# A change to a kernel

A Trainium2 kernel in Tile. Each change is traced through the code before it is run; then its result is given, and at the end why.

## The inputs

From the reference program:

~~~python
D_MODEL = 1024
BATCH = 1
SEQ = 1024
DEPTH = 2
HEAD_DIM = 64
ROPE_THETA = 10000.0
Q_BLOCK = 128
NORM_EPS = 1e-6
NEG_INF = -1e30
BIG = 1e30
NSA_HEADS = 8
NSA_GROUPS = 2
NSA_HPG = NSA_HEADS // NSA_GROUPS
CMP_BLOCK = 32
CMP_STRIDE = 16
SEL_BLOCK = 64
SEL_TOPK = 16
WINDOW = 512
NSA_Q_CHUNK = 64
DIFF_HEADS = 4
DIFF_VDIM = 2 * HEAD_DIM
SB_HEADS = D_MODEL // HEAD_DIM
SB_WIDTH = SB_HEADS * HEAD_DIM
FFN_HIDDEN = -(-(8 * D_MODEL) // (3 * 256)) * 256
NSA_Q_W = NSA_HEADS * HEAD_DIM
NSA_KV_W = NSA_GROUPS * HEAD_DIM
NSA_GATE_W = 3 * NSA_HEADS
DIFF_QK_W = DIFF_HEADS * 2 * HEAD_DIM
DIFF_V_W = DIFF_HEADS * DIFF_VDIM
EVEN_SIZES = (NSA_Q_W, NSA_KV_W, NSA_KV_W, NSA_KV_W, NSA_KV_W, NSA_KV_W, NSA_KV_W,
              NSA_GATE_W, DIFF_QK_W, DIFF_QK_W, DIFF_V_W)
EVEN_IN = sum(EVEN_SIZES)
EVEN_OUT = NSA_HEADS * HEAD_DIM + DIFF_HEADS * DIFF_VDIM
N_EVEN = (DEPTH + 1) // 2
N_ODD = DEPTH // 2
kernel_name = "nsa_diff_stickbreaking_hybrid"
def setup_inputs(seed: int = 0) -> dict:
    key = jax.random.key(seed)
    ks = jax.random.split(key, 24)
    d = D_MODEL
    return {
        "x": _nrm(ks[0], (BATCH, SEQ, d), 1.0),
        "norm_mix": 1.0 + _nrm(ks[1], (DEPTH, d), 0.02),
        "norm_ffn": 1.0 + _nrm(ks[2], (DEPTH, d), 0.02),
        "norm_final": 1.0 + _nrm(ks[3], (d,), 0.02),
        "even_w_in": _nrm(ks[4], (N_EVEN, d, EVEN_IN), d ** -0.5),
        "even_w_out": _nrm(ks[5], (N_EVEN, EVEN_OUT, d), EVEN_OUT ** -0.5),
        "cmp_pos_k": _nrm(ks[6], (N_EVEN, CMP_BLOCK, HEAD_DIM), 0.3),
        "cmp_w_k": _nrm(ks[7], (N_EVEN, CMP_BLOCK * HEAD_DIM, HEAD_DIM), (CMP_BLOCK * HEAD_DIM) ** -0.5),
        "cmp_pos_v": _nrm(ks[8], (N_EVEN, CMP_BLOCK, HEAD_DIM), 0.3),
        "cmp_w_v": _nrm(ks[9], (N_EVEN, CMP_BLOCK * HEAD_DIM, HEAD_DIM), (CMP_BLOCK * HEAD_DIM) ** -0.5),
        "diff_lq1": _nrm(ks[10], (N_EVEN, HEAD_DIM), 0.1),
        "diff_lk1": _nrm(ks[11], (N_EVEN, HEAD_DIM), 0.1),
        "diff_lq2": _nrm(ks[12], (N_EVEN, HEAD_DIM), 0.1),
        "diff_lk2": _nrm(ks[13], (N_EVEN, HEAD_DIM), 0.1),
        "diff_subln": 1.0 + _nrm(ks[14], (N_EVEN, DIFF_VDIM), 0.02),
        "odd_w_in": _nrm(ks[15], (N_ODD, d, 3 * SB_WIDTH), d ** -0.5),
        "odd_w_out": _nrm(ks[16], (N_ODD, SB_WIDTH, d), SB_WIDTH ** -0.5),
        "ffn_w_gate": _nrm(ks[17], (DEPTH, d, FFN_HIDDEN), d ** -0.5),
        "ffn_w_up": _nrm(ks[18], (DEPTH, d, FFN_HIDDEN), d ** -0.5),
        "ffn_w_down": _nrm(ks[19], (DEPTH, FFN_HIDDEN, d), FFN_HIDDEN ** -0.5),
    }
def setup_inputs(seed=0):
    import zlib
    import numpy as np
    out = dict(_drawn_inputs(seed))
    spreads = {}
    factors = {'norm_ffn': 3.044,
     'norm_final': 3.002,
     'cmp_pos_k': 8.0,
     'diff_lq1': 8.0,
     'diff_subln': 4.751}
    for name, (base, spread) in spreads.items():
        noise = np.random.default_rng([zlib.crc32(name.encode()), seed]).standard_normal(out[name].shape)
        drawn = base * np.exp(spread * noise) if base else spread * noise
        out[name] = __import__('jax').numpy.asarray(drawn.astype(out[name].dtype))
    for name, factor in factors.items():
        out[name] = (out[name] * factor).astype(out[name].dtype)
    return out
~~~

## The kernel

This version passes the check below.

~~~python
import math
from contextlib import ExitStack
import numpy as np
import concourse.bass as bass
import concourse.tile as tile
from concourse import mybir
from concourse.masks import make_identity
from concourse._compat import with_exitstack
F32 = mybir.dt.float32
F32R = mybir.dt.float32r
BF16 = mybir.dt.bfloat16
AF = mybir.ActivationFunctionType
ALU = mybir.AluOpType
AX = mybir.AxisListType
PSUM = bass.MemoryType.PSUM
DRAM = bass.MemoryType.DRAM
S = 1024
D = 1024
NT = S // 128
KT = D // 128
FH = 2816
HT = FH // 128
EPS = 1e-6
NEG = -1e30
LAM_INIT = 0.8 - 0.6 * math.exp(-0.3 * 0)
SCALE = 64 ** -0.5
NQ0, KC0, VC0, KS0, VS0, KW0, VW0, GL0, DQ0, DK0, DV0 = (
    0, 512, 640, 768, 896, 1024, 1152, 1280, 1304, 1816, 2328)
@with_exitstack
def trunk(ctx: ExitStack, tc: tile.TileContext, x, norm_mix, norm_ffn, norm_final,
          even_w_in, even_w_out, cmp_pos_k, cmp_w_k, cmp_pos_v, cmp_w_v,
          diff_lq1, diff_lk1, diff_lq2, diff_lk2, diff_subln,
          odd_w_in, odd_w_out, ffn_w_gate, ffn_w_up, ffn_w_down, rope_tab, out):
    nc = tc.nc
    x_d = x[0]
    out_d = out[0]
    cp = ctx.enter_context(tc.tile_pool(name="cp", bufs=1))
    hp = ctx.enter_context(tc.tile_pool(name="hp", bufs=1))
    wp = ctx.enter_context(tc.tile_pool(name="wp", bufs=3))
    ps = ctx.enter_context(tc.tile_pool(name="ps", bufs=2, space=PSUM))
    dp = ctx.enter_context(tc.tile_pool(name="dp", bufs=1, space=DRAM))
    def pool(name, bufs):
        return tc.tile_pool(name=name, bufs=bufs, reuse_waits="tile")
    def ps_s(name):
        return ps.tile([128, 2, 512], F32, name=name, tag="s", bufs=2)
    def ps_t(name):
        return ps.tile([128, 512], F32, name=name, tag="t", bufs=2)
    def ps_o(name):
        return ps.tile([128, 512], F32, name=name, tag="o", bufs=1)
    def ps_pj(name):
        return ps.tile([128, 512], F32, name=name, tag="pj", bufs=1)
    ident = cp.tile([128, 128], F32, name="ident")
    make_identity(nc, ident)
    ident_r = cp.tile([128, 128], F32R, name="ident_r")
    nc.vector.tensor_copy(ident_r, ident)
    ident_b = cp.tile([128, 128], BF16, name="ident_b")
    nc.vector.tensor_copy(ident_b, ident)
    zero = cp.tile([128, 128], F32, name="zero")
    nc.vector.memset(zero, 0.0)
    def mask_tile(name, pattern, base, cmul, op, shape):
        m = cp.tile(shape, BF16, name=name)
        nc.gpsimd.memset(m, 0.0)
        nc.gpsimd.affine_select(m, m, pattern=pattern, compare_op=op, fill=NEG,
                                base=base, channel_multiplier=cmul)
        return m
    m_causal = mask_tile("m_causal", [[-1, 128]], 0, 1, ALU.is_ge, [128, 128])
    m_strict = mask_tile("m_strict", [[-1, 128]], -1, 1, ALU.is_ge, [128, 128])
    m_far = mask_tile("m_far", [[1, 128]], -1, -1, ALU.is_ge, [128, 128])
    def load_w(src, row0, nkt, segs, name, lo_eng=None, wpool=None):
        n = sum(w for _, w in segs)
        kpu = min(nkt, 1024 // n)
        units = []
        for k0 in range(0, nkt, kpu):
            kn = min(kpu, nkt - k0)
            raw = wp.tile([128, 1024], F32, name=f"{name}r{k0}", tag="raw", bufs=2)
            rv = raw[:, :kn * n].rearrange("p (k n) -> p k n", n=n)
            c = 0
            for off, w in segs:
                nc.sync.dma_start(
                    rv[:, :, c:c + w],
                    src[row0 + k0 * 128:row0 + (k0 + kn) * 128, off:off + w]
                    .rearrange("(k p) n -> p k n", p=128))
                c += w
            hi = (wpool or wp).tile([128, 1024], F32R, name=f"{name}h{k0}", tag="whi")
            lo = (wpool or wp).tile([128, 1024], F32R, name=f"{name}l{k0}", tag="wlo")
            nc.gpsimd.tensor_scalar(hi[:, :kn * n], raw[:, :kn * n], 1.0, 1.0,
                                    op0=ALU.mult, op1=ALU.mult)
            (lo_eng or nc.vector).tensor_tensor(lo[:, :kn * n], raw[:, :kn * n],
                                    hi[:, :kn * n].bitcast(F32), op=ALU.subtract)
            units.append((hi, lo))
        def at(kt):
            hi, lo = units[kt // kpu]
            j = (kt % kpu) * n
            return hi[:, j:j + n], lo[:, j:j + n]
        return at
    def mm3(o, a, b, start, stop):
        nc.tensor.matmul(o, a[0], b[0], start=start, stop=False)
        nc.tensor.matmul(o, a[0], b[1], start=False, stop=False)
        nc.tensor.matmul(o, a[1], b[0], start=False, stop=stop)
    def new_h(name):
        return [(hp.tile([128, KT, 512], F32R, name=f"{name}h{f}", tag=f"hTh{f}"),
                 hp.tile([128, KT, 512], F32R, name=f"{name}l{f}", tag=f"hTl{f}"))
                for f in range(2)]
    def h_tok(h, kt, tt):
        hi, lo = h[tt // 4]
        c = (tt % 4) * 128
        return hi[:, kt, c:c + 128], lo[:, kt, c:c + 128]
    def h_half(h, kt, f):
        return h[f][0][:, kt, :], h[f][1][:, kt, :]
    def alt(pf, i):
        return pf[i % len(pf)] if pf else None
    def proj_tok(h, tt, w, n, name, p=None):
        o = ps_pj(name) if p is None else p(name)
        for kt in range(KT):
            mm3(o[:, :n], h_tok(h, kt, tt), w(kt), kt == 0, kt == KT - 1)
        return o
    mhalf = cp.tile([128, 1], F32, name="mhalf")
    nc.vector.memset(mhalf, -0.5)
    def rstd_of(sp, ss, n, name):
        v = sp.tile([128, 1], F32, name=f"{name}v", tag="rsv", bufs=4)
        nc.vector.tensor_scalar(v, ss, 1.0 / n, EPS, op0=ALU.mult, op1=ALU.add)
        r = sp.tile([128, 1], F32, name=f"{name}r", tag="rsr", bufs=4)
        nc.gpsimd.tensor_tensor(r, v, mhalf, op=ALU.pow)
        return r
    def load_gain(sp, row, name):
        g = sp.tile([128, D], F32, name=name, tag="gain", bufs=1)
        nc.sync.dma_start(g, row.partition_broadcast(128))
        return g
    def norm_tile(sp, xt, gain, name):
        y = sp.tile([128, D], F32, name=f"{name}y", tag="ny", bufs=2)
        ss = sp.tile([128, 1], F32, name=f"{name}ss", tag="nss", bufs=4)
        nc.scalar.activation(y, xt, AF.Square, accum_out=ss)
        r = rstd_of(sp, ss, D, name)
        nc.vector.scalar_tensor_tensor(y, xt, r, gain, op0=ALU.mult, op1=ALU.mult)
        return y
    def put_h(h, y, tt, name):
        for b in range(2):
            t = ps_t(f"{name}t{b}")
            tv = t.rearrange("p (k c) -> p k c", c=128)
            for k in range(4):
                nc.tensor.transpose(tv[:, k, :], y[:, (b * 4 + k) * 128:(b * 4 + k + 1) * 128], ident)
            hi, lo = h[tt // 4]
            c = (tt % 4) * 128
            hs = hi[:, b * 4:b * 4 + 4, c:c + 128]
            nc.scalar.copy(hs, tv)
            nc.vector.tensor_tensor(lo[:, b * 4:b * 4 + 4, c:c + 128], tv, hs.bitcast(F32),
                                    op=ALU.subtract)
    def qk(s, qs, kst, k0, nk, masks):
        if nk <= 512:
            banks = [(0, 0, nk)]
        else:
            banks = [(0, 0, nk // 2), (1, nk // 2, nk // 2)]
        for b, off, n in banks:
            here = [(mo - off, m) for mo, m in masks if off <= mo < off + n]
            nn = max(n, 192)
            for i in range(2):
                nc.tensor.matmul(s[:, b, :nn], qs[i], kst[:, k0 + off:k0 + off + nn],
                                 start=i == 0, stop=(i == 1 and not here))
            for i, (mo, m) in enumerate(here):
                nc.tensor.matmul(s[:, b, mo:mo + 128], ident_b, m, start=False,
                                 stop=i == len(here) - 1)
        if nk <= 512:
            return s[:, 0, :nk]
        return s[:, :, :nk // 2]
    def like(p, sv, c0, nk):
        v = p[:, c0:c0 + nk]
        return v if len(sv.shape) == 2 else v.rearrange("p (b n) -> p b n", b=2)
    def softmax(sm, sv, pv, name, clamp=False):
        nmx = sm.tile([128, 1], F32, name=f"{name}m", tag="nmx", bufs=8)
        nc.vector.tensor_reduce(nmx, sv, axis=AX.X if len(sv.shape) == 2 else AX.XY,
                                op=ALU.max, negate=True)
        if clamp:
            nc.vector.tensor_scalar_min(nmx, nmx, 1e29)
        rs = sm.tile([128, 1], F32, name=f"{name}s", tag="rs", bufs=8)
        nc.scalar.activation(pv, sv, AF.Exp, bias=nmx, accum_out=rs)
        if clamp:
            nc.vector.tensor_scalar_max(rs, rs, 1e-30)
        r = sm.tile([128, 1], F32, name=f"{name}r", tag="rr", bufs=8)
        nc.vector.reciprocal(r, rs)
        return rs, r
    def run_segments(segs):
        pend = []
        lags = (0, 1, 2, 3)
        def push(u):
            pend.append(u)
            for st, lag in enumerate(lags):
                if len(pend) > lag and pend[-1 - lag] and pend[-1 - lag][st]:
                    pend[-1 - lag][st]()
        for units, fills in segs:
            work = [g for f in fills for g in [f]]
            n = sum(9 for _ in work)
            taken = 0
            def step():
                while work:
                    try:
                        next(work[0])
                        return True
                    except StopIteration:
                        work.pop(0)
                return False
            for i, u in enumerate(units):
                push(u)
                want = -(-n * (i + 1) // max(1, len(units)))
                while taken < want and step():
                    taken += 1
            while step():
                pass
        for _ in range(max(lags)):
            push(None)
    oT_d = dp.tile([KT, 128, S], F32, name="oT_d")
    def even_attention():
        ap = ctxA.enter_context(pool("ap", 2))
        sm = ctxA.enter_context(pool("smA", 4))
        sub = ap.tile([128, 128], F32, name="sub", bufs=1)
        nlam = ap.tile([128, 1], F32, name="nlam", bufs=1)
        h = new_h("ha")
        with pool("na", 2) as np_:
            gain = load_gain(np_, norm_mix[0], "gainA")
            for tt in range(NT):
                xt = np_.tile([128, D], F32, name=f"xa{tt}", tag="xa", bufs=3)
                nc.sync.dma_start(xt, x_d[tt * 128:(tt + 1) * 128, :])
                put_h(h, norm_tile(np_, xt, gain, f"na{tt}"), tt, f"pa{tt}")
        rope = ap.tile([128, NT, 160], F32, name="rope", bufs=1)
        nc.sync.dma_start(rope, rope_tab.rearrange("(t p) c -> p t c", p=128))
        gates = ap.tile([128, NT, 24], F32, name="gates", bufs=1)
        m_cmp = ap.tile([128, NT, 128], BF16, name="m_cmp", bufs=1)
        nc.gpsimd.memset(m_cmp, 0.0)
        nc.gpsimd.affine_select(m_cmp, m_cmp, pattern=[[128, NT], [-16, 128]],
                                compare_op=ALU.is_ge, fill=NEG, base=-31, channel_multiplier=1)
        w_in = even_w_in[0]
        def rope_on(src, n, tt, dst, name, scaled=False):
            nh = n // 64
            t1 = ap.tile([128, 256], F32, name=f"{name}t1", tag="rt1", bufs=1)
            t2 = ap.tile([128, 256], F32, name=f"{name}t2", tag="rt2", bufs=1)
            cc = rope[:, tt, None, 0:32].to_broadcast([128, 2 * nh, 32])
            ssn = rope[:, tt, None, 96:160] if scaled else rope[:, tt, None, 32:96]
            ssn = ssn.to_broadcast([128, nh, 64])
            t1v = t1[:, :n].rearrange("p (h d) -> p h d", d=32)
            sv = src.rearrange("p (h d) -> p h d", d=32)
            if scaled:
                nc.vector.scalar_tensor_tensor(t1v, sv, SCALE, cc, op0=ALU.mult, op1=ALU.mult)
            else:
                nc.vector.tensor_tensor(t1v, sv, cc, op=ALU.mult)
            nc.vector.tensor_tensor(
                t2[:, :n].rearrange("p (h t d) -> p h t d", t=2, d=32),
                src.rearrange("p (h t d) -> p h t d", t=2, d=32)[:, :, ::-1, :],
                ssn.rearrange("p h (t d) -> p h t d", t=2), op=ALU.mult)
            nc.gpsimd.tensor_tensor(dst, t1[:, :n], t2[:, :n], op=ALU.add)
        def q_chunk(c0, name, done, pf=None):
            w = load_w(w_in, 0, KT, [(c0, 256)], name, nc.gpsimd)
            q = ap.tile([128, NT, 256], F32, name=f"{name}qn", tag="qn", bufs=2)
            done(q)
            for tt in range(NT):
                o = proj_tok(h, tt, w, 256, f"{name}o{tt}", alt(pf, tt))
                rope_on(o[:, :256], 256, tt, q[:, tt, :], f"{name}_{tt}", True)
                yield
        def kv_chunk(segs, name, split_v, done, pf=None):
            w = load_w(w_in, 0, KT, segs, name, nc.gpsimd)
            ks = [ap.tile([128, S], F32R, name=f"{name}k{i}", tag="K", bufs=4) for i in range(2)]
            if split_v:
                vs = [ap.tile([128, NT, 128], F32R, name=f"{name}v{i}", tag="V", bufs=4) for i in range(2)]
            else:
                vs = ap.tile([128, NT, 128], F32, name=f"{name}v", tag="V", bufs=4)
            done((ks, vs))
            khls = []
            def k_stack(tt):
                t = ps_t(f"{name}kt{tt}").bitcast(F32R)
                for i in range(2):
                    nc.tensor.transpose(t[:, i * 128:(i + 1) * 128],
                                        khls[tt][:, i].rearrange("p a d -> p (a d)"), ident_r)
                for i in range(2):
                    nc.scalar.copy(ks[i][:, tt * 128:(tt + 1) * 128], t[:, i * 128:(i + 1) * 128].bitcast(F32))
            for tt in range(NT):
                o = proj_tok(h, tt, w, 256, f"{name}o{tt}", alt(pf, tt))
                kr = ap.tile([128, 128], F32, name=f"{name}kr{tt}", tag="kr")
                rope_on(o[:, :128], 128, tt, kr, f"{name}_{tt}")
                khl = ap.tile([128, 2, 2, 64], F32R, name=f"{name}khl{tt}", tag="khl", bufs=3)
                khls.append(khl)
                kv = kr.rearrange("p (g d) -> p g d", d=64)
                nc.scalar.copy(khl[:, :, 0, :], kv)
                nc.vector.tensor_tensor(khl[:, :, 1, :], kv, khl[:, :, 0, :].bitcast(F32), op=ALU.subtract)
                if split_v:
                    for i in range(2):
                        src = o[:, 128 + i * 64:192 + i * 64]
                        nc.scalar.copy(vs[i][:, tt, 0:64], src)
                        nc.vector.tensor_tensor(vs[i][:, tt, 64:128], src,
                                                vs[i][:, tt, 0:64].bitcast(F32), op=ALU.subtract)
                else:
                    nc.scalar.copy(vs[:, tt, :], o[:, 128:256])
                if tt > 1:
                    k_stack(tt - 2)
                yield
            k_stack(NT - 2)
            k_stack(NT - 1)
            yield
        kcst = ap.tile([128, 2, 192], F32R, name="kcst", bufs=1)
        vcst = ap.tile([128, 2, 128], F32R, name="vcst", bufs=1)
        for g in range(2):
            nc.vector.tensor_copy(kcst[:, g, 64:192], zero)
            nc.vector.tensor_copy(vcst[64:128, g, :], zero[64:128, :])
        def compress():
            with pool("cm", 1) as cm:
                wk = cm.tile([128, 16, 64], F32, name="wk")
                wv = cm.tile([128, 16, 64], F32, name="wv")
                nc.sync.dma_start(wk, cmp_w_k[0].rearrange("(j p) c -> p j c", p=128))
                nc.sync.dma_start(wv, cmp_w_v[0].rearrange("(j p) c -> p j c", p=128))
                pos = cm.tile([16, 2, 128], F32, name="pos")
                nc.sync.dma_start(pos[:, 0, :], cmp_pos_k[0].rearrange("(j o) d -> j (o d)", o=2))
                nc.sync.dma_start(pos[:, 1, :], cmp_pos_v[0].rearrange("(j o) d -> j (o d)", o=2))
                posT = cm.tile([128, 2, 16], F32, name="posT")
                t = ps_t("posp")
                for i in range(2):
                    nc.tensor.transpose(t[:, i * 16:(i + 1) * 16], pos[:, i, :], ident[:16, :16])
                nc.vector.tensor_copy(posT, t[:, :32].rearrange("p (i j) -> p i j", i=2))
                w = load_w(w_in, 0, KT, [(KC0, 256), (GL0, 24)], "cg")
                nat = ap.tile([128, NT, 256], F32, name="cnat", tag="qn", bufs=2)
                for tt in range(NT):
                    o = proj_tok(h, tt, w, 280, f"cgo{tt}", alt((ps_pj, ps_o), tt))
                    rope_on(o[:, :128], 128, tt, nat[:, tt, :128], f"cg_{tt}")
                    nc.scalar.copy(nat[:, tt, 128:], o[:, 128:256])
                    nc.scalar.activation(gates[:, tt, :], o[:, 256:280], AF.Sigmoid)
                lam4 = cm.tile([128, 4, 64], F32, name="lam4", bufs=1)
                for i, a in enumerate((diff_lq1, diff_lk1, diff_lq2, diff_lk2)):
                    nc.sync.dma_start(lam4[:, i, :], a[0].partition_broadcast(128))
                lamp = cm.tile([128, 2, 64], F32, name="lamp", bufs=1)
                nc.vector.tensor_tensor(lamp, lam4[:, 0::2, :], lam4[:, 1::2, :], op=ALU.mult)
                lam2 = cm.tile([128, 2], F32, name="lam2", bufs=1)
                nc.vector.tensor_reduce(lam2, lamp, axis=AX.X, op=ALU.add)
                nc.scalar.activation(lam2, lam2, AF.Exp)
                nc.vector.scalar_tensor_tensor(nlam, lam2[:, 1:2], -LAM_INIT, lam2[:, 0:1],
                                               op0=ALU.add, op1=ALU.subtract)
                nc.sync.dma_start(sub, diff_subln[0].partition_broadcast(128))
                nc.vector.tensor_scalar_mul(sub, sub, 1.0 - LAM_INIT)
                for i, wc in enumerate((wk, wv)):
                    a2 = cm.tile([128, 2, S], F32, name=f"a2{i}", tag="a2")
                    for f in range(2):
                        t = ps_t(f"a2t{i}{f}")
                        for k in range(4):
                            nc.tensor.transpose(t[:, k * 128:(k + 1) * 128],
                                                nat[:, f * 4 + k, i * 128:(i + 1) * 128], ident)
                        for g in range(2):
                            sl = slice(g * 64, (g + 1) * 64)
                            nc.scalar.copy(a2[0:64, g, f * 512:(f + 1) * 512], t[sl, :])
                            c = 1 - f
                            nc.vector.tensor_copy(a2[64:128, g, f * 512 - 1 + c:(f + 1) * 512 - 1], t[sl, c:])
                    xx = cm.tile([128, 16, 2, 64], F32, name=f"xx{i}")
                    nc.vector.memset(xx[:, :, :, 63:64], 0.0)
                    for j in range(16):
                        nc.vector.tensor_scalar_add(
                            xx[:, j, :, 0:63], a2[:, :, 2 * j:2 * j + 16 * 62 + 1:16],
                            posT[:, i, j:j + 1])
                    oc = ps_t(f"cmp{i}")
                    for j in range(16):
                        nc.tensor.matmul(oc[:64, :128], wc[:, j, :],
                                         xx[:, j].rearrange("p g n -> p (g n)"),
                                         start=j == 0, stop=j == 15)
                    ov = oc[:64, :128].rearrange("p (g n) -> p g n", g=2)
                    if i == 0:
                        nc.scalar.copy(kcst[0:64, :, 0:64], ov)
                        nc.vector.tensor_tensor(kcst[64:128, :, 0:64], ov,
                                                kcst[0:64, :, 0:64].bitcast(F32), op=ALU.subtract)
                    else:
                        vt = cm.tile([64, 128], F32, name="vcT")
                        nc.scalar.copy(vt, oc[:64, :128])
                        for g in range(2):
                            t = ps_t(f"vct{g}")
                            nc.tensor.transpose(t[:64, :64], vt[:, g * 64:(g + 1) * 64], ident[:64, :64])
                            nc.scalar.copy(vcst[0:64, g, 0:64], t[:64, :64])
                            nc.vector.tensor_tensor(vcst[0:64, g, 64:128], t[:64, :64],
                                                    vcst[0:64, g, 0:64].bitcast(F32), op=ALU.subtract)
        def q_stack(q, qb, p, name):
            ap = at_
            src = q[:, qb, p * 128:(p + 1) * 128].rearrange("p (h d) -> p h d", d=64)
            src = src[:, :, None, :].to_broadcast([128, 2, 2, 64])
            qh = ap.tile([128, 2, 2, 64], F32R, name=f"{name}qh", tag="qh")
            ql = ap.tile([128, 2, 2, 64], F32R, name=f"{name}ql", tag="ql")
            nc.gpsimd.tensor_scalar(qh, src, 1.0, 1.0, op0=ALU.mult, op1=ALU.mult)
            nc.gpsimd.tensor_tensor(ql, src, qh.bitcast(F32), op=ALU.subtract)
            t = ps_t(f"{name}qt").bitcast(F32R)
            for i in range(2):
                for j, qq in enumerate((qh, ql)):
                    nc.tensor.transpose(t[:, (i * 2 + j) * 128:(i * 2 + j + 1) * 128],
                                        qq[:, i].rearrange("p a d -> p (a d)"), ident_r)
            st = ap.tile([128, 2, 2, 128], F32R, name=f"{name}qs", tag="qs")
            nc.scalar.copy(st, t.bitcast(F32).rearrange("p (i j c) -> p i j c", i=2, j=2))
            return [(st[:, i, 0, :], st[:, i, 1, :]) for i in range(2)]
        def pv2(o, ptiles, blocks, first, last, name):
            ap = at_
            n = len(blocks)
            for b in range(0, n, 2):
                bl = blocks[b:b + 2]
                w = 256 * len(bl)
                t = ps_t(f"{name}pt{b}")
                for j, (c0, _) in enumerate(bl):
                    for i in range(2):
                        nc.tensor.transpose(t[:, (2 * j + i) * 128:(2 * j + i + 1) * 128],
                                            ptiles[i][:, c0:c0 + 128], ident)
                ph = ap.tile([128, 512], F32R, name=f"{name}ph{b}", tag="pth")
                pl = ap.tile([128, 512], F32R, name=f"{name}pl{b}", tag="ptl")
                nc.scalar.copy(ph[:, :w], t[:, :w])
                nc.vector.tensor_tensor(pl[:, :w], t[:, :w], ph[:, :w].bitcast(F32), op=ALU.subtract)
                for j, (_, v) in enumerate(bl):
                    for k, pp in enumerate((ph, pl)):
                        nc.tensor.matmul(o, v, pp[:, j * 256:(j + 1) * 256],
                                         start=first and b + j == 0 and k == 0,
                                         stop=last and b + j == n - 1 and k == 1)
        def nsa_units(g, q, ks, vs, kw, vw):
            ap = at_
            def unit(qb, p, box, sel):
                nm = f"n{g}{qb}{p}" + ("s" if sel else "w")
                kb0 = 0 if sel else max(0, qb - 4)
                nk = (qb - kb0 + 1) * 128
                heads = [g * 4 + 2 * p + i for i in range(2)]
                pts = []
                def s0():
                    if not sel:
                        box["qs"] = q_stack(q(), qb, p, nm)
                def s1():
                    qs = box["qs"]
                    kst = (ks if sel else kw)()
                    for i in range(2):
                        s = ps_s(f"{nm}{i}")
                        masks = [(nk - 128, m_causal)]
                        if not sel and qb >= 4:
                            masks.append((0, m_far))
                        sv = qk(s, qs[i], kst, kb0 * 128, nk, masks)
                        if not sel:
                            c0 = 320 if nk > 512 else 0
                            for j in range(2):
                                nc.tensor.matmul(s[:, 1, c0:c0 + 192], qs[i][j], kcst[:, g, :],
                                                 start=j == 0, stop=False)
                            nc.tensor.matmul(s[:, 1, c0:c0 + 128], ident_b, m_cmp[:, qb, :],
                                             start=False, stop=True)
                        pt = ap.tile([128, S], F32, name=f"{nm}p{i}", tag="P", bufs=6)
                        gi = heads[i] * 3
                        _, r = softmax(sm, sv, like(pt, sv, 0, nk), f"{nm}{i}")
                        gc = gates[:, qb, gi + 1:gi + 2] if sel else gates[:, qb, gi + 2:gi + 3]
                        nc.gpsimd.tensor_scalar(pt[:, :nk], pt[:, :nk], r, gc, op0=ALU.mult, op1=ALU.mult)
                        if not sel:
                            _, rc = softmax(sm, s[:, 1, c0:c0 + 128], pt[:, 640:768], f"{nm}c{i}", clamp=qb == 0)
                            nc.gpsimd.tensor_scalar(pt[:, 640:768], pt[:, 640:768], rc, gates[:, qb, gi:gi + 1],
                                                    op0=ALU.mult, op1=ALU.mult)
                        pts.append(pt)
                def s2():
                    v = (vs if sel else vw)()
                    blocks = [(k * 128, v[:, kb0 + k, :]) for k in range(nk // 128)]
                    if not sel:
                        blocks.append((640, vcst[:, g, :]))
                        box["o"] = ps_o(f"{nm}o")[:, :256]
                    o = box["o"]
                    pv2(o, pts, blocks, not sel, sel, nm)
                    if sel:
                        tmp = ap.tile([64, 256], F32, name=f"{nm}ot", tag="otmp", bufs=1)
                        nc.scalar.copy(tmp, o[64:128, :])
                        os_ = ap.tile([128, 128], F32, name=f"{nm}os", tag="ost")
                        for i in range(2):
                            nc.vector.tensor_tensor(os_[i * 64:(i + 1) * 64, :], o[0:64, i * 128:(i + 1) * 128],
                                                    tmp[:, i * 128:(i + 1) * 128], op=ALU.add)
                        nc.sync.dma_start(oT_d[g * 2 + p, :, qb * 128:(qb + 1) * 128], os_)
                return s0, s1, s2, None
            out_ = []
            for qb in range(NT):
                for p in range(2):
                    box = {}
                    out_.append(unit(qb, p, box, False))
                    out_.append(unit(qb, p, box, True))
            return out_
        def diff_units(hd, q, k, v):
            ap = at_
            def unit(qb):
                nm = f"d{hd}{qb}"
                nk = (qb + 1) * 128
                box = {}
                def s0():
                    box["qs"] = q_stack(q(), qb, hd % 2, nm)
                def s1():
                    qs = box["qs"]
                    pts, sums, recs = [], [], []
                    for m in range(2):
                        s = ps_s(f"{nm}s{m}")
                        sv = qk(s, qs[m], k()[m], 0, nk, [(nk - 128, m_causal)])
                        pt = ap.tile([128, S], F32, name=f"{nm}p{m}", tag="P", bufs=6)
                        rs, r = softmax(sm, sv, like(pt, sv, 0, nk), f"{nm}{m}")
                        pts.append(pt)
                        sums.append(rs)
                        recs.append(r)
                    c2 = sm.tile([128, 1], F32, name=f"{nm}c2", tag="c2")
                    nc.vector.scalar_tensor_tensor(c2, recs[1], nlam, sums[0], op0=ALU.mult, op1=ALU.mult)
                    nc.vector.scalar_tensor_tensor(pts[0][:, :nk], pts[1][:, :nk], c2, pts[0][:, :nk],
                                                   op0=ALU.mult, op1=ALU.add)
                    box["p"], box["r"] = pts[0], recs[0]
                def s2():
                    p0, vv = box["p"], v()
                    o = ps_o(f"{nm}o")[:, :128]
                    for b in range(0, qb + 1, 4):
                        nb = min(4, qb + 1 - b)
                        t = ps_t(f"{nm}pt{b}")
                        for j in range(nb):
                            nc.tensor.transpose(t[:, j * 128:(j + 1) * 128],
                                                p0[:, (b + j) * 128:(b + j + 1) * 128], ident)
                        pt = ap.tile([128, 512], F32, name=f"{nm}pT{b}", tag="pth")
                        nc.scalar.copy(pt[:, :nb * 128], t[:, :nb * 128])
                        for j in range(nb):
                            nc.tensor.matmul(o, pt[:, j * 128:(j + 1) * 128], vv[:, b + j, :],
                                             start=b + j == 0, stop=b + j == qb)
                    on = ap.tile([128, 128], F32, name=f"{nm}on", tag="on")
                    ss = sm.tile([128, 1], F32, name=f"{nm}ss", tag="dss")
                    nc.scalar.activation(on, o, AF.Square, scale=box["r"], accum_out=ss)
                    rst = rstd_of(sm, ss, 128, nm)
                    c1 = sm.tile([128, 1], F32, name=f"{nm}c1", tag="c1")
                    nc.vector.tensor_tensor(c1, rst, box["r"], op=ALU.mult)
                    nc.vector.scalar_tensor_tensor(on, o, c1, sub, op0=ALU.mult, op1=ALU.mult)
                    box["on"] = on
                def s3():
                    t = ps_t(f"{nm}ot")
                    nc.tensor.transpose(t[:, :128], box["on"], ident)
                    os_ = ap.tile([128, 128], F32, name=f"{nm}os", tag="ost")
                    nc.scalar.copy(os_, t[:, :128])
                    nc.sync.dma_start(oT_d[4 + hd, :, qb * 128:(qb + 1) * 128], os_)
                return s0, s1, s2, s3
            return [unit(qb) for qb in range(NT)]
        compress()
        at_ = ctxA.enter_context(pool("at", 2))
        st = {}
        def fill_q(key, c0, pf=None):
            return q_chunk(c0, key, lambda v: st.__setitem__(key, v), pf)
        def fill_kv(key, segs, split_v, pf=None):
            return kv_chunk(segs, key, split_v, lambda v: st.__setitem__(key, v), pf)
        def fill_d(hd):
            return fill_kv(f"dk{hd}", [(DK0 + hd * 128, 128), (DV0 + hd * 128, 128)], False)
        def nsa(g):
            return nsa_units(g, lambda: st[f"q{g}"], lambda: st["ks"][0][g], lambda: st["ks"][1][g],
                             lambda: st["kw"][0][g], lambda: st["kw"][1][g])
        def diff(hd):
            return diff_units(hd, lambda: st[f"dq{hd // 2 * 2}"], lambda: st[f"dk{hd}"][0],
                              lambda: st[f"dk{hd}"][1])
        run_segments([
            ([], [fill_kv("ks", [(KS0, 256)], True, (ps_pj, ps_o)), fill_kv("kw", [(KW0, 256)], True, (ps_pj, ps_o)),
                 fill_q("q0", NQ0, (ps_pj, ps_o))]),
            (nsa(0), [fill_q("q1", NQ0 + 256)]),
            (nsa(1), [fill_q("dq0", DQ0), fill_d(0)]),
            (diff(0), [fill_d(1)]),
            (diff(1), [fill_q("dq2", DQ0 + 256), fill_d(2)]),
            (diff(2), [fill_d(3)]),
            (diff(3), []),
        ])
    def out_proj(o_dram, w_src, res, xs, name):
        h = new_h(name)
        for tt in range(NT):
            nc.sync.dma_start(xs[tt], res[tt * 128:(tt + 1) * 128, :])
        for kt in range(KT):
            raw = wp.tile([128, S], F32, name=f"{name}r{kt}", tag="raw", bufs=2)
            nsp = 1 if kt < KT - 1 else 4
            for i in range(nsp):
                w = S // nsp
                nc.sync.dma_start(raw[:, i * w:(i + 1) * w], o_dram[kt, :, i * w:(i + 1) * w])
            for i in range(max(2, nsp)):
                w = S // max(2, nsp)
                hi, lo = h[i * w // 512]
                c = i * w % 512
                src = raw[:, i * w:(i + 1) * w]
                nc.scalar.copy(hi[:, kt, c:c + w], src)
                nc.vector.tensor_tensor(lo[:, kt, c:c + w], src, hi[:, kt, c:c + w].bitcast(F32),
                                        op=ALU.subtract)
        for c in range(4):
            w = load_w(w_src, 0, KT, [(c * 256, 256)], f"{name}w{c}")
            for tt in range(NT):
                o = proj_tok(h, tt, w, 256, f"{name}o{c}{tt}", alt((ps_t, ps_pj, ps_t), tt))
                xv = xs[tt][:, c * 256:(c + 1) * 256]
                nc.vector.tensor_tensor(xv, o[:, :256], xv, op=ALU.add)
    def ffn(layer, o_dram, w_out, res, name, last):
        with pool(f"{name}fx", 1) as fx:
            xs = [fx.tile([128, D], F32, name=f"{name}x{tt}") for tt in range(NT)]
            out_proj(o_dram, w_out, res, xs, f"o{name}")
            ffn_body(layer, xs, name, last)
    def ffn_body(layer, xs, name, last):
        h = new_h(name)
        with pool(f"{name}fn", 2) as fn:
            gain = load_gain(fn, norm_ffn[layer], f"{name}g")
            for tt in range(NT):
                put_h(h, norm_tile(fn, xs[tt], gain, f"{name}n{tt}"), tt, f"{name}p{tt}")
        with pool(f"{name}fp", 2) as fp, pool(f"{name}wd", 3) as wd:
            acts = {}
            def gate_up(i):
                wg = load_w(ffn_w_gate[layer], 0, KT, [(i * 128, 128)], f"{name}g{i}")
                wu = load_w(ffn_w_up[layer], 0, KT, [(i * 128, 128)], f"{name}u{i}")
                ah = fp.tile([128, S], F32R, name=f"{name}ah{i}", tag="ah", bufs=5)
                al = fp.tile([128, S], F32R, name=f"{name}al{i}", tag="al", bufs=5)
                for f in range(2):
                    s = ps_s(f"{name}s{i}{f}")
                    for j, w in enumerate((wg, wu)):
                        for kt in range(KT):
                            mm3(s[:, j, :], w(kt), h_half(h, kt, f), kt == 0, kt == KT - 1)
                    a = fp.tile([128, 512], F32, name=f"{name}a{i}{f}", tag="fa")
                    nc.scalar.activation(a, s[:, 0, :], AF.Silu)
                    nc.vector.tensor_tensor(a, a, s[:, 1, :], op=ALU.mult)
                    sl = slice(f * 512, (f + 1) * 512)
                    nc.gpsimd.tensor_scalar(ah[:, sl], a, 1.0, 1.0, op0=ALU.mult, op1=ALU.mult)
                    nc.vector.tensor_tensor(al[:, sl], a, ah[:, sl].bitcast(F32), op=ALU.subtract)
                acts[i] = (ah, al)
            def down(grp):
                for c in range(2):
                    w = load_w(ffn_w_down[layer], grp[0] * 128, len(grp), [(c * 512, 512)],
                               f"{name}d{grp[0]}{c}", wpool=wd)
                    for tt in range(NT):
                        o = ps_t(f"{name}o{grp[0]}{c}{tt}")
                        for j, i in enumerate(grp):
                            ah, al = acts[i]
                            sl = slice(tt * 128, (tt + 1) * 128)
                            mm3(o, (ah[:, sl], al[:, sl]), w(j), j == 0, j == len(grp) - 1)
                        xv = xs[tt][:, c * 512:(c + 1) * 512]
                        nc.vector.tensor_tensor(xv, o, xv, op=ALU.add)
                for i in grp:
                    del acts[i]
            sizes = [4, 4, 4, 4, 3, 3]
            groups, i = [], 0
            for n in sizes:
                groups.append(list(range(i, i + n)))
                i += n
            done = 0
            for gi, grp in enumerate(groups):
                want = min(HT, grp[-1] + 2)
                while done < want:
                    gate_up(done)
                    done += 1
                down(grp)
        with pool(f"{name}fl", 2) as fl:
            last(fl, xs)
    o2T_d = dp.tile([KT, 128, S], F32, name="o2T_d")
    x2_d = dp.tile([S, D], F32, name="x2_d")
    def sb_attention(h):
        w_in = odd_w_in[0]
        with pool("sa", 2) as sa:
            vbox, qbox = {}, {}
            def v_chunk(i, pf=None):
                w = load_w(w_in, 0, KT, [(2 * D + i * 256, 256)], f"sv{i}", nc.gpsimd)
                vs = [sa.tile([128, NT, 2, 128], F32R, name=f"sv{i}{j}", tag="V", bufs=3) for j in range(2)]
                vbox[2 * i], vbox[2 * i + 1] = vs
                for tt in range(NT):
                    o = proj_tok(h, tt, w, 256, f"svo{i}{tt}", alt(pf, tt))
                    for j in range(2):
                        src = o[:, j * 128:(j + 1) * 128].rearrange("p (h d) -> p h d", d=64)
                        nc.scalar.copy(vs[j][:, tt, :, 0:64], src)
                        nc.vector.tensor_tensor(vs[j][:, tt, :, 64:128], src,
                                                vs[j][:, tt, :, 0:64].bitcast(F32), op=ALU.subtract)
                    yield
            def qk_chunk(i, pf=None):
                st = []
                for hh in range(2):
                    st.append([sa.tile([128, S], F32R, name=f"sq{i}{hh}{j}", tag=f"st{j}", bufs=3)
                               for j in range(3)])
                qbox[i] = st
                for j, c0 in enumerate((0, D)):
                    w = load_w(w_in, 0, KT, [(c0 + i * 128, 128)], f"sqk{i}{j}", nc.gpsimd)
                    for f in range(2):
                        o = (alt(pf, f) or ps_pj)(f"sqo{i}{j}{f}")
                        for kt in range(KT):
                            mm3(o, w(kt), h_half(h, kt, f), kt == 0, kt == KT - 1)
                            if kt == 3:
                                yield
                        hi = sa.tile([128, 512], F32R, name=f"sqh{i}{j}{f}", tag="sqh", bufs=1)
                        lo = sa.tile([128, 512], F32R, name=f"sql{i}{j}{f}", tag="sql", bufs=1)
                        if j == 0:
                            nc.scalar.mul(hi, o, SCALE)
                            nc.vector.scalar_tensor_tensor(lo, o, SCALE, hi.bitcast(F32),
                                                           op0=ALU.mult, op1=ALU.subtract)
                        else:
                            nc.scalar.copy(hi, o)
                            nc.vector.tensor_tensor(lo, o, hi.bitcast(F32), op=ALU.subtract)
                        sl = slice(f * 512, (f + 1) * 512)
                        for hh in range(2):
                            pr = slice(hh * 64, (hh + 1) * 64)
                            if j == 0:
                                parts = [(q, half, src) for q, src in enumerate((hi, lo)) for half in range(2)]
                            else:
                                parts = [(2, 0, hi), (2, 1, lo)]
                            for q, half, src in parts:
                                nc.sync.dma_start(st[hh][q][half * 64:(half + 1) * 64, sl].bitcast(F32),
                                                  src[pr, :].bitcast(F32))
                        yield
            def unit(i, hh, c):
                nm = f"b{i}{hh}{c}"
                pts = []
                def s1():
                    q1, q2, kst = qbox[i][hh]
                    for qb in (2 * c, 2 * c + 1):
                        nk = (qb + 1) * 128
                        s = ps_s(f"{nm}s{qb}")
                        qsl = slice(qb * 128, (qb + 1) * 128)
                        sv = qk(s, (q1[:, qsl], q2[:, qsl]), kst, 0, nk, [(nk - 128, m_strict)])
                        e = sa.tile([128, S], F32, name=f"{nm}e{qb}", tag="E", bufs=6)
                        m = sa.tile([128, S], F32, name=f"{nm}m{qb}", tag="M", bufs=2)
                        nc.scalar.activation(like(m, sv, 0, nk), sv, AF.Sigmoid, scale=-1.0)
                        nc.scalar.activation(like(e, sv, 0, nk), sv, AF.Sigmoid)
                        mr = m[:, :nk][:, ::-1]
                        nc.vector.tensor_tensor_scan(mr, mr, zc[:, :1].to_broadcast([128, nk]), 1.0,
                                                     op0=ALU.mult, op1=ALU.add)
                        nc.vector.tensor_tensor(e[:, :nk - 1], e[:, :nk - 1], m[:, 1:nk], op=ALU.mult)
                        pts.append(e)
                def s2():
                    v = vbox[i]
                    o = ps_o(f"{nm}o")[:, :256]
                    nb = 2 * c + 2
                    for b in range(0, nb, 2):
                        t = ps_t(f"{nm}t{b}")
                        tv = t.rearrange("p (j c) -> p j c", j=2)
                        lastb = b == nb - 2
                        for j in range(2):
                            for k in range(2):
                                if lastb and j == 1 and k == 0:
                                    continue
                                nc.tensor.transpose(tv[:, j, k * 128:(k + 1) * 128],
                                                    pts[k][:, (b + j) * 128:(b + j + 1) * 128], ident)
                        w = 256 if lastb else 512
                        ph = sa.tile([128, 512], F32R, name=f"{nm}ph{b}", tag="pth")
                        pl = sa.tile([128, 512], F32R, name=f"{nm}pl{b}", tag="ptl")
                        nc.scalar.copy(ph[:, :w], t[:, :w])
                        nc.vector.tensor_tensor(pl[:, :w], t[:, :w], ph[:, :w].bitcast(F32), op=ALU.subtract)
                        if lastb:
                            pd = sa.tile([128, 128], F32, name=f"{nm}pd{b}", tag="ptd", bufs=1)
                            nc.scalar.copy(pd, t[:, 384:512])
                        for j in range(1 if lastb else 2):
                            for k, pp in enumerate((ph, pl)):
                                nc.tensor.matmul(o, v[:, b + j, hh, :], pp[:, j * 256:(j + 1) * 256],
                                                 start=b + j == 0 and k == 0, stop=False)
                        if lastb:
                            nc.tensor.matmul(o[:, 128:256], v[:, b + 1, hh, :].bitcast(F32), pd,
                                             start=False, stop=True)
                    tmp = sa.tile([64, 256], F32, name=f"{nm}ot", tag="otmp")
                    nc.scalar.copy(tmp, o[64:128, :])
                    nc.vector.tensor_tensor(tmp, o[0:64, :], tmp, op=ALU.add)
                    nc.sync.dma_start(o2T_d[i, hh * 64:(hh + 1) * 64, c * 256:(c + 1) * 256], tmp)
                return None, s1, s2, None
            zc = sa.tile([128, 1], F32, name="zc", bufs=1)
            nc.vector.memset(zc, 0.0)
            segs = [([], [v_chunk(0, (ps_pj, ps_o)), qk_chunk(0, (ps_pj, ps_o))])]
            for i in range(8):
                fills = []
                if i < 7:
                    fills.append(qk_chunk(i + 1))
                    if i % 2 == 1:
                        fills.insert(0, v_chunk((i + 1) // 2))
                segs.append(([unit(i, hh, c) for hh in range(2) for c in range(NT // 2)], fills))
            run_segments(segs)
    with ExitStack() as ctxA:
        even_attention()
    hbox = []
    def mid(fp, xs):
        gain = load_gain(fp, norm_mix[1], "gainC")
        h = new_h("hc")
        for tt in range(NT):
            nc.sync.dma_start(x2_d[tt * 128:(tt + 1) * 128, :], xs[tt])
            put_h(h, norm_tile(fp, xs[tt], gain, f"nc{tt}"), tt, f"pc{tt}")
        hbox.append(h)
    def fin(fp, xs):
        gain = load_gain(fp, norm_final, "gainF")
        for tt in range(NT):
            y = norm_tile(fp, xs[tt], gain, f"nf{tt}")
            nc.sync.dma_start(out_d[tt * 128:(tt + 1) * 128, :], y)
    ffn(0, oT_d, even_w_out[0], x_d, "f0", mid)
    sb_attention(hbox[0])
    ffn(1, o2T_d, odd_w_out[0], x2_d, "f1", fin)
_INS = ["x", "norm_mix", "norm_ffn", "norm_final", "even_w_in", "even_w_out",
        "cmp_pos_k", "cmp_w_k", "cmp_pos_v", "cmp_w_v",
        "diff_lq1", "diff_lk1", "diff_lq2", "diff_lk2", "diff_subln",
        "odd_w_in", "odd_w_out", "ffn_w_gate", "ffn_w_up", "ffn_w_down"]
def _rope_table():
    inv = (1.0 / (np.float32(10000.0) ** (np.arange(0, 64, 2, dtype=np.float32) / np.float32(64)))).astype(np.float32)
    ang = np.arange(S, dtype=np.float32)[:, None] * inv[None, :]
    c, s = np.cos(ang), np.sin(ang)
    return np.ascontiguousarray(np.concatenate([c, -s, s, -s * np.float32(SCALE), s * np.float32(SCALE)], axis=1).astype(np.float32))
def kernel(**inputs):
    import concourse.bacc as _bacc
    from concourse.bass_utils import run_bass_kernel_spmd as _run
    nc = _bacc.Bacc("TRN2", target_bir_lowering=False, num_devices=1)
    arrays, args = {}, []
    for name in _INS:
        a = np.ascontiguousarray(inputs[name])
        arrays[f"in_{name}_dram"] = a
        args.append(nc.dram_tensor(f"in_{name}_dram", a.shape, mybir.dt.from_np(a.dtype), kind="ExternalInput").ap())
    a = _rope_table()
    arrays["in_rope_dram"] = a
    args.append(nc.dram_tensor("in_rope_dram", a.shape, mybir.dt.from_np(a.dtype), kind="ExternalInput").ap())
    args.append(nc.dram_tensor("out_0_dram", (1, S, D), F32, kind="ExternalOutput").ap())
    with tile.TileContext(nc, schedule_with_timeline_sim=True) as tc:
        trunk(tc, *args)
    r = _run(nc, [arrays], core_ids=[0])
    return r.results[0]["out_0_dram"]
~~~

## The check

Each version is built for the chip and then run in the instruction-level simulator with its race detector on. The run must end, and the outputs must be finite and agree with the reference within bounds. A version can fail by a data race, a semaphore race, a deadlock, NaN or inf, wrong values, a read of memory that it has not written, or a refusal by the build. The simulator fills memory that was never written with NaN and refuses most reads of bytes that still belong to an earlier tile. Tile gives a tile its slot at its first write; tiles of one tag take their slots in the order in which the code first writes them, while other ready work may be reordered; a deadlock over slots is found when the kernel is built.

## Change 1, to the kernel above

~~~diff
--- before.py
+++ after.py
@@ -44,11 +44,11 @@
     def ps_s(name):
         return ps.tile([128, 2, 512], F32, name=name, tag="s", bufs=2)
     def ps_t(name):
-        return ps.tile([128, 512], F32, name=name, tag="t", bufs=2)
+        return ps.tile([128, 512], F32, name=name, tag="t", bufs=3)
     def ps_o(name):
         return ps.tile([128, 512], F32, name=name, tag="o", bufs=1)
     def ps_pj(name):
-        return ps.tile([128, 512], F32, name=name, tag="pj", bufs=1)
+        return ps.tile([128, 512], F32, name=name, tag="t", bufs=3)
     ident = cp.tile([128, 128], F32, name="ident")
     make_identity(nc, ident)
     ident_r = cp.tile([128, 128], F32R, name="ident_r")
@@ -656,8 +656,6 @@
                         o = (alt(pf, f) or ps_pj)(f"sqo{i}{j}{f}")
                         for kt in range(KT):
                             mm3(o, w(kt), h_half(h, kt, f), kt == 0, kt == KT - 1)
-                            if kt == 3:
-                                yield
                         hi = sa.tile([128, 512], F32R, name=f"sqh{i}{j}{f}", tag="sqh", bufs=1)
                         lo = sa.tile([128, 512], F32R, name=f"sql{i}{j}{f}", tag="sql", bufs=1)
                         if j == 0:
~~~

### Trace

1. The diff by hunk.
 - `ps_t`: PSUM tag "t" goes from 2 to 3 slots of one bank.
 - `ps_pj`: its tile moves from tag "pj" (1 slot) to tag "t" (3 slots).
 - `qk_chunk`: the `yield` at `kt == 3` goes, so each (j, f) half is one piece and a chunk has 4 yields, not 8.

2. PSUM space. Tag "s" is `[128, 2, 512]` F32, 2 banks times 2 slots = 4. Tag "t" is 3 and "o" is 1. The sum is 8 banks of 2 KiB, which is the whole of PSUM as the Trainium skill's page "PSUM — Partial Sum Buffer" gives it. Before it was 4+2+1+1 = 8. Both users of "t" name the same shape and `bufs=3`. Space closes.

3. Accumulation groups. Each projection opens its own tile with `start=kt == 0`. Two live tiles sit in different banks, so one group's start cannot clear another's bits. With the `yield` gone, no projection group is split by other code either. That closes on `kt == 0, kt == KT - 1`.

4. Question: can projection tiles fill "t" while the transposes of `s2`, now behind them in the same tag, are what they wait for? Take `sb_attention`, segment 0, where only `qk_chunk(1)` is filled. n = 9 and there are 8 units, so want = 2, 3, 4. Pieces P1, P2 follow push(u0), P3 follows push(u1), P4 follows push(u2).
 Tags st0..st2 have 3 slots and chunk 0 holds two. The second tile of chunk 1 therefore needs chunk 0's hh=0 tile free, last read by `s1` of u3. The DMAs out of P1's `sqh` (bufs=1) wait, so P2, P3 and P4 hold "t". The transpose tile of u0.s2 comes before P4 and gets its turn.
 Tag E has 6 slots: u0, u1, u2 fill them, and u0.s2 frees two for u3.s1. So u3.s1 runs, the st slot is freed, and the chain moves on. No cycle here.

5. Segment 1 (i=1). Since `i % 2 == 1`, fills = [v_chunk(1), qk_chunk(2)], n = 18, and after push(u0) want = ceil(18/8) = 3. Three pieces of `v_chunk(1)` are emitted: tt = 0, 1, 2. `alt(pf, tt)` is None, so `proj_tok` calls `ps_pj`, and three tiles PV0, PV1, PV2 are first written in "t", which has exactly 3 slots.

6. What releases PV0? Its readers are the copies and subtractions into `vs[0]` and `vs[1]`. Tag "V" has `bufs=3`. `v_chunk(0)` wrote V0 and V1. In `v_chunk(1)`, V2 takes the third slot, while V3 (`vs[1]`) needs V0 or V1 released. V1 is `vbox[1]`, read by segment 1's own units. V0 is `vbox[0]`, read by segment 0's `s2`.

7. Where is V0's last read? Lags are 0, 1, 2, 3. Segment 1's push(u0) runs segment 0's u7.s1 and u6.s2. Its push(u1) runs segment 0's u7.s2. So u7.s2 stands in the code after the three pieces. For c = 3, nb = 8, and it opens four `ps_t` tiles before its matmuls on `v[:, b + j, hh, :]` can finish.

8. The cycle: u7.s2's transposes need a "t" slot. First writes within the tag follow code order, so PV0, PV1 and PV2 come before them. Each of the three stays live until its `vs[1]` copy and subtraction are done. Those need V3's slot, hence V0's release, hence u7.s2. Reordering other ready work does not help: the pending readers of all three PV tiles write V3, and V1's readers come later still and need "t" as well.

9. Was this open before? With "pj" a separate single slot, PV0 would hold only that slot, and u7.s2 would find "t" free, free V0, then let V3 be written. The shared tag joins the two waits. The removed `yield` does not take part, since `v_chunk` never had it.

10. Other places, briefly. `out_proj` cycles `(ps_t, ps_pj, ps_t)`, all now "t", and each tile is read by one add into `xs`, so it drains. `compress` alternates "t" and "o" and its tiles are read at once. The operands keep their dtypes and engines, and no unwritten bytes are newly read.

11. Weighing: the circular wait in segment 1 does not depend on timing, as it follows from slot counts 3 and 3 and code order. No race or wrong value is met before it. The forecast is a deadlock over slots, found at build.

Verdict before the run: it deadlocks (chance of passing: 4 in 100).

### Result

The version deadlocked.

~~~text
DeadlockException: Deadlock detected!
Tile sqk21h0_17890 (needed by I-17892, InstTensorScalarPtr from kernel.py::86) is waiting for a slot of tag 'whi' of pool 'wp' (bufs=3); all of that tag's slots are held by sqk20h0_17742, sv1h0_17320, sv1h4_17326.
Tile sqk31r0_18361 (needed by I-18362, InstDMACopy from kernel.py::79) is waiting for a slot of tag 'raw' of pool 'wp' (bufs=2); all of that tag's slots are held by sqk21r0_17888, sqk30r0_18204.
Tile sv11_17331 (needed by I-17359, InstTensorCopy from kernel.py::643) is waiting for a slot of tag 'V' of pool 'sa' (bufs=3); all of that tag's slots are held by sv00_16349, sv01_16350, sv10_17330.
Tile b013t0_17440 (needed by I-17441, InstMatmult from kernel.py::710) is waiting for a slot of tag 't' of pool 'ps' (bufs=3); all of that tag's slots are held by svo10_17332, svo11_17361, svo12_17390.
Tile b102e4_17656 (needed by I-17659, InstActivation from kernel.py::692) is waiting for a slot of tag 'E' of pool 'sa' (bufs=6); all of that tag's slots are held by b013e6_17256, b013e7_17268, b100e0_17423, b100e1_17433, b101e2_17558, b101e3_17568.
Tile b103s6_17783 (needed by I-17784, InstMatmult from kernel.py::157) is waiting for a slot of tag 's' of pool 'ps' (bufs=2); all of that tag's slots are held by b102s4_17650, b102s5_17662.
If the tiles on a line above must be live at the same time, raise bufs= for their tag or give some of them another tag.
  line 783, in kernel: with tile.TileContext(nc, schedule_with_timeline_sim=True) as tc:
~~~

## Trying a fix

Steps 5 to 8 found it: svo10, svo11 and svo12 hold all 3 slots of "t" awaiting sv11, which awaits sv00, while b013t0 needs "t". At most two such tiles may precede b013's transposes; an empty first piece in v_chunk delays the third, without SBUF.

~~~diff
--- before.py
+++ after.py
@@ -634,4 +634,5 @@
             vbox, qbox = {}, {}
             def v_chunk(i, pf=None):
+                yield
                 w = load_w(w_in, 0, KT, [(2 * D + i * 256, 256)], f"sv{i}", nc.gpsimd)
                 vs = [sa.tile([128, NT, 2, 128], F32R, name=f"sv{i}{j}", tag="V", bufs=3) for j in range(2)]
~~~

After push(u0) the three steps now emit svo10 and svo11 only, so b013t0 comes third and can run, free sv00 and let sv11 be written. Segments 3 and 5 follow the same order. The odd segments now take 13 pieces, reached by want = 14; qk_chunk starts after u3.s1. Segment 0's extra step is empty, and no space changes. The remaining risk is a hidden wait in the even segments, where u0.s2 keeps one slot. Chance of passing: 84 in 100.

The patched version passed the check.

The check passed, so the code order with two projection tiles ahead of the transposes closes the cycle; the patched version was not run on a chip. The patch cures the fault for the check and keeps all three hunks, giving up only how early the `v_chunk` pieces, and the `qk_chunk` pieces behind them in the odd segments, start. "Segment 0's extra step" falls in the entry without units before it; segment 0 has no `v_chunk`. The code shows no other place to mend.

## Why change 1 failed

Tiles of one tag are first written in code order, as the check's description states, and when every slot is held a later tile waits for an earlier one to be released. Merging two tags is safe only if no full set of holders waits on a user queued behind them. Before the change, the separate single "pj" slot kept these projection tiles out of "t", so the transposes of `s2` did not queue behind them and that stage could free the oldest "V" tile.

On a chip. The build stops while the instructions are being ordered, so no program exists and nothing reaches a chip.

The trace in hindsight. The forecast was right, by the real cause. Steps 5 to 8 decided it, and they hold: three pieces before `s2` of the last segment-0 unit, three "t" slots, three "V" slots. Recounted: ceil(18/8) = 3; lag 2 puts that `s2` at the second push; nb = 8 gives four transpose tiles. Step 4's finding that segment 0 drains agrees with the message, where the last unit of that segment is the one waiting for "t". The patched version keeps the shared tag with three slots and passes with one piece fewer ahead of that `s2`, which bears out the count.

To carry over. When two users of separate PSUM tags are merged into one, count how many tiles of the first are written before the second's next tile, and check, where they can fill the shared slots, whether their release waits on that second user, directly or through another full tag as "V" here. An unchanged total of banks does not answer this.
